# A change to a kernel

A Trainium2 kernel in Tile for eight cores. Each change is traced through the code before it is run; then its result is given, and at the end why.

## The inputs

From the reference program:

~~~python
D_MODEL = 1024
BATCH = 1
SEQ = 1024
DEPTH = 1
CHUNK = 64
N_META = 16
BLOCK = math.gcd(N_META, CHUNK)
N_MIXERS = 2
N_LAYERS_A = (DEPTH + N_MIXERS - 1) // N_MIXERS
N_LAYERS_B = DEPTH // N_MIXERS
EPS = 1e-6
D_FF = 2816
A_HEADS = 8
A_DK = D_MODEL // 2 // A_HEADS
A_DV = D_MODEL // A_HEADS
A_CONV = 4
A_QK = A_HEADS * A_DK
A_V = A_HEADS * A_DV
A_COLS = 2 * A_QK + 2 * A_V + 2 * A_HEADS
B_HEADS = 8
B_DK = 128
B_DV = D_MODEL // B_HEADS
B_F = B_HEADS * B_DK
B_I = B_HEADS * B_DV
B_COLS = 2 * B_F + 2 * B_I
kernel_name = 'hybrid_mlstm_hgrn2_macaron_trunk'
_drawn_inputs = setup_float32
def setup_float32(seed: int = 0) -> dict:
    key = jax.random.key(0)
    ks = jax.random.split(key, 16)
    f32 = jnp.float32
    x = jax.random.normal(ks[0], (BATCH, SEQ, D_MODEL), f32)
    meta_tokens = jax.random.normal(ks[1], (N_META, D_MODEL), f32)
    norm_gains = 1.0 + 0.1 * jax.random.normal(ks[2], (DEPTH, 6, D_MODEL), f32)
    ffn_w_in = jax.random.normal(ks[3], (DEPTH, 2, D_MODEL, 2 * D_FF), f32) * D_MODEL ** -0.5
    ffn_w_out = jax.random.normal(ks[4], (DEPTH, 2, D_FF, D_MODEL), f32) * D_FF ** -0.5
    a_w_in = jax.random.normal(ks[5], (N_LAYERS_A, D_MODEL, A_COLS), f32) * D_MODEL ** -0.5
    a_conv_w = jax.random.normal(ks[6], (N_LAYERS_A, A_CONV, 2 * A_QK), f32) * A_CONV ** -0.5
    a_conv_b = 0.01 * jax.random.normal(ks[7], (N_LAYERS_A, 2 * A_QK), f32)
    i_bias = 0.1 * jax.random.normal(ks[8], (N_LAYERS_A, A_HEADS), f32)
    f_bias_a = jnp.linspace(3.0, 6.0, A_HEADS, dtype=f32)[None, :] + 0.1 * jax.random.normal(ks[9], (N_LAYERS_A, A_HEADS), f32)
    a_gate_b = jnp.concatenate([i_bias, f_bias_a], axis=-1)
    a_w_out = jax.random.normal(ks[10], (N_LAYERS_A, A_V, D_MODEL), f32) * A_V ** -0.5
    b_w_in = jax.random.normal(ks[11], (N_LAYERS_B, D_MODEL, B_COLS), f32) * D_MODEL ** -0.5
    b_f_bias = 0.1 * jax.random.normal(ks[12], (N_LAYERS_B, B_F), f32)
    b_lb_raw = 0.5 * jax.random.normal(ks[13], (DEPTH, B_F), f32)
    b_g_norm = 1.0 + 0.1 * jax.random.normal(ks[14], (N_LAYERS_B, B_I), f32)
    b_w_out = jax.random.normal(ks[15], (N_LAYERS_B, B_I, D_MODEL), f32) * B_I ** -0.5
    return {'x': x, 'meta_tokens': meta_tokens, 'norm_gains': norm_gains, 'ffn_w_in': ffn_w_in,
            'ffn_w_out': ffn_w_out, 'a_w_in': a_w_in, 'a_conv_w': a_conv_w, 'a_conv_b': a_conv_b,
            'a_gate_b': a_gate_b, 'a_w_out': a_w_out, 'b_w_in': b_w_in, 'b_f_bias': b_f_bias,
            'b_lb_raw': b_lb_raw, 'b_g_norm': b_g_norm, 'b_w_out': b_w_out}
def setup_float32(seed=0):
    import zlib
    import numpy as np
    out = dict(_drawn_inputs(seed))
    spreads = {}
    factors = {'a_conv_b': 3.946}
    for name, (base, spread) in spreads.items():
        noise = np.random.default_rng([zlib.crc32(name.encode()), seed]).standard_normal(out[name].shape)
        drawn = base * np.exp(spread * noise) if base else spread * noise
        out[name] = __import__('jax').numpy.asarray(drawn.astype(out[name].dtype))
    for name, factor in factors.items():
        out[name] = (out[name] * factor).astype(out[name].dtype)
    return out
def setup_inputs():
    return {k: jnp.asarray(v).astype(jnp.bfloat16) for k, v in setup_float32(0).items()}
~~~

## The kernel

This version passes the check below. Parts that the changes do not touch are left out, as marked.

~~~python
import contextlib
import math
from concourse import mybir
import concourse.bass as bass
from concourse.libnrt import ArmIdentity
from concourse.replica_groups import get_dma_mask_from_physical
BF = mybir.dt.bfloat16
F32 = mybir.dt.float32
AF = mybir.ActivationFunctionType
ALU = mybir.AluOpType
ET = mybir.EngineType
GROUPS = [list(range(8))]
D = 1024
EPS = 1e-6
KSCALE = 8.0
NEG = -1.0e30
def core_at(arm, logical):
    return next(a.pa for a in (ArmIdentity(k, n=512) for k in range(512))
                if a.logical == logical and a.node_id_4 == arm.node_id_4)
def target(arm):
    return core_at(arm, arm.logical - arm.logical % 8)
def input_shard_spec():
    return {}
def bc(ap, axis, n):
    v = ap.unsqueeze(axis)
    shape = list(v.shape)
    shape[axis] = n
    return v.to_broadcast(shape)
def kernel(tc, ins, outs):
# ... lines 30 to 33 left out
    MT = [128, 128, 96]
    stack = contextlib.ExitStack()
    with stack:
        wp = stack.enter_context(tc.sbuf_pool(name="wp", bufs=1))
        cp = stack.enter_context(tc.sbuf_pool(name="cp", bufs=1))
        actp = stack.enter_context(tc.sbuf_pool(name="actp", bufs=1))
        work = stack.enter_context(tc.sbuf_pool(name="work", bufs=2))
        pp = stack.enter_context(tc.psum_pool(name="pp", bufs=8))
        def bank(name):
            return pp.tile([128, 512], F32, name=name, tag="bank")
        pid = nc.sync.partition_id()
        manual = contextlib.ExitStack()
        manual.enter_context(tc.manual_schedule(engines={ET.PE, ET.Activation, ET.DVE, ET.Pool}))
        ident = cp.tile([128, 128], BF, name="ident")
        identf = cp.tile([128, 128], F32, name="identf")
        ones_d = cp.tile([128, 128], BF, name="ones_d")
        ones_2d = cp.tile([128, 128], BF, name="ones_2d")
        onesf = cp.tile([128, 128], F32, name="onesf")
        eps = cp.tile([128, 1], F32, name="eps")
        mhalf = cp.tile([128, 1], F32, name="mhalf")
        tiny = cp.tile([128, 1], F32, name="tiny")
        logk = cp.tile([128, 1], F32, name="logk")
# ... lines 56 to 66 left out
        NR = [8, 8, 6]
        recv = [actp.tile([128, NR[m], 130], BF, name=f"recv{m}") for m in range(3)]
        zr = actp.tile([8, 2, 130], F32, name="zr")
        zq = actp.tile([128, 8, 130], BF, name="zq")
        vr = actp.tile([128, 8, 130], BF, name="vr")
        yr = actp.tile([128, 8, 128], BF, name="yr")
        GN = 98
        sstack = stack.enter_context(contextlib.ExitStack())
        sp_ = sstack.enter_context(tc.sbuf_pool(name="startup", bufs=1))
        ug = sp_.tile([128, 8, GN], BF, name="ug")
        gat = [sp_.tile([128, 8, 4 * GN], BF, name=f"gat{i}") for i in range(2)]
        stack_cc = stack.enter_context(contextlib.ExitStack())
        cc = stack_cc.enter_context(tc.collective(
            replica_groups=GROUPS, shared_outs=[b[:] for b in (*recv, zr, zq, vr, yr, *gat)], sems=9))
        def exchange(i, dst, src, pattern="R p S f -> S p R f", repeat=None):
            how = {"repeat": repeat} if repeat else {"rearrange": pattern}
            inc = cc.remote_dma_broadcast_einops(dst, src, remote_sem=cc.sems[i], **how)
            cc.wait_inc(cc.sems[i], inc, acquire=[dst])
        def warm(n):
            w = bank("warm")
            for _ in range(n):
                nc.tensor.matmul(w[:, 0:128], lhsT=ones_d[:], rhs=ones_d[:], start=True, stop=True, skip_group_check=True)
        warm(20)
        win0 = sp_.tile([128, 8, 2, 352], BF, name="win0")
        def xtile(name, n=128):
            return sp_.tile([128, 1024], BF, name=name, tag="xt", bufs=5)
        xt = [xtile("x0"), xtile("x1")]
        BN = [256, 4 * GN, 4 * GN]
        u1T = sp_.tile([128, 8, 256], BF, name="u1T")
# ... lines 96 to 98 left out
        graw = sp_.tile([48, 128], BF, name="graw")
        for t in range(2):
            nc.sync.dma_start(out=xt[t][:], in_=x[128 * t:128 * t + 128, :])
        nc.scalar.dma_start(out=graw[:], in_=ins["norm_gains"][0].rearrange("i (k p) -> (i k) p", p=128))
        nc.sync.dma_start(out=xg[0:96], in_=x.rearrange("(o r) d -> o r d", r=128)[2:8, bass.ds(pid * 16, 16)])
        nc.sync.dma_start(out=xg[96:98], in_=meta[bass.ds(pid * 2, 2), :])
        wsrc = ins["ffn_w_in"][0, 0].rearrange("(k p) (h f) -> p k h f", p=128, h=2)
        for k in range(4):
            for h in range(2):
                nc.sync.dma_start(out=win0[:, 2 * k:2 * k + 2, h],
                                  in_=wsrc[:, 2 * k:2 * k + 2, h, bass.ds(pid * 352, 352)])
        nc.sync.dma_start(out=xo[:], in_=x[bass.ds(pid * 128, 128), :])
        cw = cp.tile([5, 128], BF, name="cw")
        gb = cp.tile([8, 2], BF, name="gb")
        small = [(xom[0:2], meta[bass.ds(pid * 2, 2), :])]
        for g in range(2):
            small.append((gb[:, g:g + 1], ins["a_gate_b"][0, bass.ds(pid + 8 * g, 1)].partition_broadcast(8)))
        for half in range(2):
            sl = bass.ds(pid * 64 + 512 * half, 64)
            small.append((cw[0:4, 64 * half:64 * half + 64], ins["a_conv_w"][0, :, sl]))
            small.append((cw[4:5, 64 * half:64 * half + 64], ins["a_conv_b"][0:1, sl]))
        wgr = cp.tile([128, 8, 16], BF, name="wgr")
        aw = ins["a_w_in"][0].rearrange("(k p) f -> p k f", p=128)
        nc.sync.dma_start(out=wgr[:], in_=aw[:, :, 3072:3088])
        NW = 23
        last, gate = [], []
        def wload(dst, src):
            i = nc.sync.dma_start(out=dst, in_=src)
            last.append(i)
            if gate:
                tc.add_manual_dep(
                    i.ins, gate.pop().ins.name,
                    mybir.DependencyInfo(mybir.DependencyClass.Sync, mybir.DependencyReason.DATA), reason="gate")
            depth = 4 if 40 < len(last) < 73 else 5
            if len(last) > depth:
                tc.add_manual_dep(
                    i.ins, last[-1 - depth].ins.name,
                    mybir.DependencyInfo(mybir.DependencyClass.Sync, mybir.DependencyReason.DATA), reason="depth")
        def unit(name):
            return wp.tile([128, 2048], BF, name=name, tag="W", bufs=NW)
        wout1 = [[None] * 4 for _ in range(3)]
        src1 = ins["ffn_w_out"][0, 0].rearrange("(r f) d -> f r d", r=8)
        src1b = ins["ffn_w_out"][0, 0].rearrange("(r f) d -> r f d", r=8)
        for m in range(3):
            for q in range(NR[m] // 2):
                w = unit(f"wo1_{m}_{q}")[:].rearrange("p (r d) -> p r d", r=2)
                wout1[m][q] = w
                for r in range(2):
                    if m < 2:
                        wload(w[:, r], src1[128 * m:128 * m + 128, 2 * q + r])
                    else:
                        f0 = 256 + 16 * (2 * q + r)
                        wload(w[:, r], src1b[:, f0:f0 + 16])
                    if small:
                        nc.sync.dma_start(out=small[0][0], in_=small[0][1])
                        small.pop(0)
        ain = []
        for c in range(12):
            w = unit(f"ain{c}")[:].rearrange("p (k f) -> p k f", k=8)
            ain.append(w)
            for hf in range(2):
                wload(w[:, 4 * hf:4 * hf + 4], aw[:, 4 * hf:4 * hf + 4, 256 * c:256 * c + 256])
        g5 = cp.tile([128, 1024], BF, name="g5")
        nc.sync.dma_start(out=g5[:], in_=ins["norm_gains"][0, 5].partition_broadcast(128))
        aout = []
        aov = ins["a_w_out"][0].rearrange("(k p) d -> p k d", p=128)
        for q in range(4):
            w = unit(f"aout{q}")[:].rearrange("p (k d) -> p k d", k=2)
            aout.append(w)
            for j in range(2):
                wload(w[:, j], aov[:, 2 * q + j])
        win2, wout2 = {}, []
        src2 = ins["ffn_w_in"][0, 1].rearrange("(k p) (h f) -> p k h f", p=128, h=2)
        src3 = ins["ffn_w_out"][0, 1].rearrange("(f p) d -> p f d", p=128)
        def load_win2(p, qs=range(2)):
            for q in qs:
                w = unit(f"wi2_{p}_{q}")[:].rearrange("p (k h f) -> p k h f", k=4, h=2)
                win2.setdefault(p, []).append(w)
                for h in range(2):
                    wload(w[:, :, h], src2[:, 4 * q:4 * q + 4, h, 256 * p:256 * p + 256])
        def load_wout2(p):
            w = unit(f"wo2_{p}")[:].rearrange("p (f d) -> p f d", f=2)
            wout2.append(w)
            for j in range(2):
                wload(w[:, j], src3[:, 2 * p + j])
        units2 = []
        for p in range(13):
            if p < 11:
                units2 += [lambda p=p, q=q: load_win2(p, (q,)) for q in range(2)]
            if p >= 2:
                units2.append(lambda p=p: load_wout2(p - 2))
        for u in units2[:8]:
            u()
        gT = cp.tile([128, 6, 8], F32, name="gT")
        g1h = cp.tile([128, 8], F32, name="g1h")
# ... lines 194 to 196 left out
        def gains():
            nc.vector.tensor_copy(gT[:].rearrange("p a b -> p (a b)"), gpsb[:, 0:48])
            nc.vector.tensor_scalar(g1h[:], gT[:, 1], 0.5, None, ALU.mult)
            nc.vector.tensor_scalar(gT[:, 0], gT[:, 0], math.sqrt(D), None, ALU.mult)
        def norm_a(src, n, split=0):
            ss = work.tile([128, 2], F32, name="ss", bufs=9)
            rs = work.tile([128, 1], F32, name="rs", bufs=9)
            if split:
                sq = work.tile([128, 1024], BF, name="sq", bufs=1)
                nc.scalar.activation(sq[:n, 0:split], src[:, 0:split], AF.Square, accum_out=ss[:n, 0:1])
            if split < 1024:
                sqd = work.tile([128, 1024], BF, name="sqd", tag="xs", bufs=3)
                nc.vector.scalar_tensor_tensor(sqd[:n, split:1024], src[:, split:1024], 1.0, src[:, split:1024],
                                               ALU.mult, ALU.mult, accum_out=ss[:n, 1:2])
            if 0 < split < 1024:
# ... lines 212 to 218 left out
        def scale(t, src, n):
            xs[t] = work.tile([128, 1024], BF, name="xs", tag="xs", bufs=3)
            nc.vector.tensor_scalar(xs[t][:n], src, rs[t][:n], None, ALU.mult)
        def trans(t, n):
            tp = bank("tp")
            tps[t] = tp[:].bitcast(BF).rearrange("p (k t) -> p k t", k=8)
            for k in range(8):
                nc.tensor.transpose(tps[t][:, k, 0:n], xs[t][:n, 128 * k:128 * k + 128], ident[:n, :n])
        def evac(t, k0=0, k1=8):
            nc.vector.tensor_copy(u1T[:, k0:k1, 128 * t:128 * t + 128], tps[t][:, k0:k1])
        def fold(k):
            nc.vector.tensor_scalar(win0[:, k], win0[:, k], gT[:, 0, k:k + 1], None, ALU.mult)
        acts = [actp.tile([128, 8, 130], BF, name=f"act{m}", tag=f"act{m}") for m in range(3)]
        def piece_mm(m, b, pg, pu, k):
            M = MT[m]
            rhs = u1T[:, k] if b == 0 else gat[k // 4][:, 4 * b - 4:4 * b, GN * (k % 4):GN * (k % 4) + GN]
            for h, ps in ((0, pg), (1, pu)):
                nc.tensor.matmul(ps[:M, 0:BN[b]], lhsT=win0[:, k, h, 128 * m:128 * m + M], rhs=rhs,
                                 start=(k == 0), stop=(k == 7))
        def piece_ev(m, b, pg, pu):
            M = MT[m]
            sg = work.tile([128, 512], BF, name="sg", bufs=3)
# ... lines 241 to 255 left out
        def b0_mm(k):
            for m in range(3):
                piece_mm(m, 0, *b0[m], k)
# ... lines 259 to 295 left out
        xoT = cp.tile([128, 8, 130], BF, name="xoT")
# ... lines 297 to 306 left out
        def prep_res(n):
            rg = work.tile([128, 8, 130], BF, name="rg", tag="rg", bufs=1)
            rsq = work.tile([128, 8, 130], BF, name="rsq", tag="rsq", bufs=1)
            return rg, rsq
        def res_sum(rsq, n):
            sp = bank("sa")
            for d in range(8):
                nc.tensor.matmul(sp[:, 0:n], lhsT=ones_d[:], rhs=rsq[:, d, 0:n], start=(d == 0), stop=(d == 7))
            A = work.tile([128, 130], F32, name="A", tag="A", bufs=2)
            return A, lambda: nc.vector.tensor_scalar(A[:, 0:n], sp[:, 0:n], EPS, None, ALU.add)
        YG = [(0, 2), (2, 4), (4, 6), (6, 7), (7, 8)]
        DY = [(j, d - a) for j, (a, b) in enumerate(YG) for d in range(a, b)]
        def post_norm(mm, ybanks, gy, gu, res, rg, A, n, name):
            ysq = work.tile([128, 8, 130], BF, name="ysq", bufs=1)
            yg = work.tile([128, 8, 130], BF, name="yg", bufs=1)
            yx = work.tile([128, 8, 130], BF, name="yx", bufs=1)
            ygq = work.tile([128, 8, 130], BF, name="ygq", bufs=1)
            ygg = work.tile([128, 8, 130], BF, name="ygg", bufs=1)
            sp = bank("sums")
            sq = bank("sumq")
            def sumq(j):
                for d in range(*YG[j]):
                    nc.tensor.matmul(sq[:, 0:n], lhsT=ones_d[:], rhs=ysq[:, d, 0:n],
                                     start=(d == 0), stop=(d == 7), skip_group_check=True)
            def sums(j):
                for i, (st, src) in enumerate(((ones_2d, yx), (ones_d, ygq))):
                    for d in range(*YG[j]):
                        nc.tensor.matmul(sp[:, n * i:n * i + n], lhsT=st[:], rhs=src[:, d, 0:n],
                                         start=(d == 0 and i == 0), stop=(d == 7), skip_group_check=True)
            t = work.tile([128, 8, 130], BF, name="tt", bufs=1)
            ln = work.tile([128, 130], F32, name="ln")
            w = work.tile([128, 130], BF, name="w")
            r = work.tile([128, 130], BF, name="r")
            tq = work.tile([128, 130], F32, name="tq")
            last = len(YG) - 1
            def sl(j):
                return slice(*YG[j])
            def first(j):
                d0, d1 = YG[j]
                v = ybanks[j][:, 0:(d1 - d0) * n].rearrange("p (d t) -> p d t", t=n)
                nc.scalar.activation(ysq[:, sl(j), 0:n], v, AF.Square)
                nc.vector.tensor_tensor(yg[:, sl(j), 0:n], v, bc(gy[:, sl(j)], 2, n), ALU.mult)
            def second(j):
                if j == last:
                    nc.vector.tensor_tensor(ygq[:, sl(j), 0:n], yg[:, sl(j), 0:n], yg[:, sl(j), 0:n], ALU.mult)
                else:
                    nc.scalar.activation(ygq[:, sl(j), 0:n], yg[:, sl(j), 0:n], AF.Square)
                nc.vector.tensor_tensor(yx[:, sl(j), 0:n], yg[:, sl(j), 0:n], res[:, sl(j)], ALU.mult)
                nc.gpsimd.tensor_tensor(ygg[:, sl(j), 0:n], yg[:, sl(j), 0:n], bc(gu[:, sl(j)], 2, n), ALU.mult)
# ... lines 356 to 373 left out
            def tmul(eng, d0, d1):
                eng.tensor_tensor(t[:, d0:d1, 0:n], rg[:, d0:d1, 0:n], bc(w[:, 0:n], 1, d1 - d0), ALU.mult)
            def tadd(eng, d0, d1):
                eng.tensor_tensor(t[:, d0:d1, 0:n], t[:, d0:d1, 0:n], ygg[:, d0:d1, 0:n], ALU.add)
            s2 = work.tile([128, 130], F32, name="s2")
# ... lines 379 to 390 left out
            ln2 = work.tile([128, 130], F32, name="ln2")
            rho = cp.tile([128, n], BF, name="rho" + name)
# ... lines 393 to 395 left out
            rr = work.tile([128, 130], F32, name="rr")
            nc.scalar.activation(rr[:, 0:n], ln[:, 0:n], AF.Exp, scale=-1.0)
            h = cp.tile([128, 8, n], BF, name="h" + name)
            def h_fn():
                nc.vector.tensor_tensor(h[:], yg[:, :, 0:n], bc(r[:, 0:n], 1, 8), ALU.mult)
                nc.vector.tensor_tensor(h[:], h[:], res, ALU.add)
                A = work.tile([128, 130], F32, name="A", tag="A", bufs=2)
                nc.vector.tensor_tensor(A[:, 0:n], s2[:, 0:n], rr[:, 0:n], ALU.mult)
                return h, A
            return (h_fn, t, rho)
        sstack.close()
        mstack = stack.enter_context(contextlib.ExitStack())
        mx = mstack.enter_context(tc.sbuf_pool(name="mx", bufs=1, reuse_waits="tile"))
        cmask = mx.tile([128, 128], BF, name="cmask")
        nc.gpsimd.memset(cmask[:], 0.0)
        nc.gpsimd.affine_select(cmask[:], cmask[:], [[1, 128]], ALU.is_ge, -NEG, base=0, channel_multiplier=-1)
        sup = mx.tile([128, 128], F32, name="sup")
        nc.gpsimd.memset(sup[:], 1.0)
        nc.gpsimd.affine_select(sup[:], sup[:], [[1, 128]], ALU.is_gt, 0.0, base=0, channel_multiplier=-1)
        sel8 = mx.tile([128, 8, 128], BF, name="sel8")
        nc.vector.tensor_copy(sel8[:], bc(identf[:, 0:8], 2, 128))
        def padded(name, cols, dt, rows=0):
            t = mx.tile([128, cols], dt, name=name)
            nc.gpsimd.memset(t[rows:128] if rows else t[:], 0.0)
            return t
# ... lines 421 to 436 left out
        gbf = mx.tile([8, 2], F32, name="gbf")
        nc.vector.tensor_copy(gbf[:], gb[:])
        zero8 = mx.tile([128, 130], F32, name="zero8")
# ... lines 440 to 443 left out
        cwc = mx.tile([128, 5], F32, name="cwc")
        nc.vector.tensor_copy(cwc[:], cwpb[:, 0:5])
        cdiag = mx.tile([128, 4, 128], BF, name="cdiag")
        for j in range(4):
            nc.vector.tensor_scalar(cdiag[:, j], ident[:], cwc[:, j:j + 1], None, ALU.mult)
        v1 = mx.tile([128, 8, 129], BF, name="v1")
# ... lines 450 to 452 left out
        z = mx.tile([128, 3 + 16 + 1024], BF, name="z")
        nc.vector.memset(z[:, 0:3], 0.0)
        yb = [bank(f"yb{j}") for j in range(len(YG))]
        def out1_mm(m, r, d):
            nc.tensor.matmul(
                yb[DY[d][0]][:, 130 * DY[d][1]:130 * DY[d][1] + 130],
                lhsT=wout1[m][r // 2][:, r % 2, 128 * d:128 * d + 128], rhs=recv[m][:, r],
                start=(m == 0 and r == 0 and DY[d][1] == 0), stop=(m == 2 and r == NR[2] - 1), skip_group_check=True)
# ... lines 461 to 471 left out
        def out1_last(j):
            for r in range(NR[2]):
                for d in range(*YG[j]):
                    out1_mm(2, r, d)
        h1_fn, t1, rho1 = post_norm(out1_last, yb, g1h, gT[:, 2], xoT[:], rg, A1, 130, "1")
        u2 = cp.tile([128, 8, 130], BF, name="u2")
        zg = mx.tile([16, 130], F32, name="zg")
        def gates():
            zg_ps = bank("zg")
            for k in range(8):
                nc.tensor.matmul(zg_ps[:, 0:130], lhsT=wg[:, k], rhs=t1[:, k], start=(k == 0), stop=(k == 7))
            nc.vector.tensor_tensor(zg[:], zg_ps[0:16, 0:130], rho1[0:16], ALU.mult)
            exchange(3, zr[:], zg[:], "R (S g) f -> S R g f")
        def proj(dst_ps, c0, j, n, u=u2):
            for k in range(8):
                nc.tensor.matmul(dst_ps, lhsT=ain[c0 + j // 2][:, k, 128 * (j % 2):128 * (j % 2) + 128],
                                 rhs=u[:, k, 0:n], start=(k == 0 and j % 2 == 0), stop=(k == 7), skip_group_check=True)
        gi = mx.tile([8, 130], F32, name="gi")
        gf = mx.tile([8, 130], F32, name="gf")
        ga = mx.tile([8, 130], F32, name="ga")
        lf = mx.tile([8, 130], F32, name="lf")
        bl = blz[0:8]
        al = mx.tile([8, 130], F32, name="al")
        cl = mx.tile([8, 130], F32, name="cl")
        ap = apz[0:8]
        mb = mbz[0:8]
        off = mx.tile([8, 2], F32, name="off")
        cx = mx.tile([8, 2], F32, name="cx")
        am = amz[0:8, 0:16].rearrange("p (a b) -> p a b", b=2)
        dg = dgz[0:8].rearrange("p (a b) -> p a b", b=8)
        Es = mx.tile([128, 16], F32, name="Es")
        Ej = mx.tile([8, 8], F32, name="Ej")
        Ec = mx.tile([8, 1], F32, name="Ec")
        Mr = Mrz[0:8]
        Gr = Grz[0:8]
        col = mx.tile([128, 8], F32, name="col")
        amc = mx.tile([16, 1], F32, name="amc")
        ws = mx.tile([128, 8], F32, name="ws")
        wsm = mx.tile([16, 1], F32, name="wsm")
        dec = mx.tile([128, 8], F32, name="dec")
        Gc = mx.tile([128, 8], BF, name="Gc")
        emm = mx.tile([128, 8], F32, name="emm")
        W = mx.tile([128, 8, 128], BF, name="W")
        G = mx.tile([64, 8, 128], BF, name="G")
        id8 = identf[0:8, 0:8]
        E = Es[:, 7:16]
        def copy(eng, dst, src):
            if eng is nc.scalar:
                nc.scalar.activation(dst, src, AF.Copy)
            else:
                eng.tensor_copy(dst, src)
        zs = actp.tile([128, 8, 130], BF, name="zs", tag="act0")
        def qk_mm(b, u):
            ps = bank("qk")
            def mm(k):
                for jj in range(2):
                    j = 2 * b + jj
                    nc.tensor.matmul(ps[:, 130 * jj:130 * jj + 130], lhsT=ain[j // 2][:, k, 128 * (j % 2):128 * (j % 2) + 128],
                                     rhs=u[:, k], start=(k == 0 and jj == 0), stop=(k == 7), skip_group_check=True)
            return ps, mm
        def qk_all(b, u):
            ps, mm = qk_mm(b, u)
            for k in range(8):
                mm(k)
            return ps
        def qk_ev(b, ps, scaled):
            po = 64 * (b // 2)
            h0 = 4 * (b % 2)
            for odd in range(2):
                hs = slice(64 * odd, 64 * odd + 64)
                src = ps[hs, 0:260].rearrange("p (j t) -> p j t", t=130)
                dst = zs[po:po + 64, h0 + odd:h0 + odd + 3:2]
                if scaled:
                    nc.vector.tensor_tensor(dst, src, bc(rho1[hs], 1, 2), ALU.mult)
                else:
                    copy(nc.scalar, dst, src)
        qraw = mx.tile([128, 260], BF, name="qraw")
        def qk_ev_pool(b):
            po = 64 * (b // 2)
            h0 = 4 * (b % 2)
            for odd in range(2):
                hs = slice(64 * odd, 64 * odd + 64)
                nc.gpsimd.tensor_tensor(zs[po:po + 64, h0 + odd:h0 + odd + 3:2], qraw[hs].rearrange("p (j t) -> p j t", t=130),
                                        bc(rho1[hs], 1, 2), ALU.mult)
        vs = actp.tile([128, 8, 130], BF, name="vs", tag="act1")
        def v_part(b, eng, mid=lambda: None):
            ps = bank("vp")
            for jj in range(2):
                proj(ps[:, 130 * jj:130 * jj + 130], 4, 2 * b + jj, 130)
                if jj == 0:
                    mid()
            copy(eng, vs[:, 2 * b:2 * b + 2], ps[:, 0:260].rearrange("p (j t) -> p j t", t=130))
# ... lines 564 to 596 left out
        def off_mm():
            nc.tensor.matmul(offp[0:8, 1:2], lhsT=sup[0:8, 0:8], rhs=bl[:, 127:128], start=True, stop=False, skip_group_check=True)
            nc.tensor.matmul(offp[0:8, 1:2], lhsT=onesf[0:8, 0:8], rhs=bl[:, 129:130], start=False, stop=True, skip_group_check=True)
            nc.tensor.matmul(offp[0:8, 0:1], lhsT=sup[0:8, 0:8], rhs=bl[:, 129:130], start=False, stop=True, skip_group_check=True)
# ... lines 601 to 628 left out
        for hf in range(2):
            nc.gpsimd.tensor_copy(z[:, 19 + 512 * hf:531 + 512 * hf].rearrange("p (r t) -> p r t", r=4), zq[:, 4 * hf:4 * hf + 4, 0:128])
        exchange(5, vr[:], vs[:])
        mps = []
        def w_mask(hf):
            mp = bank("mp")
            mps.append(mp)
            nc.tensor.matmul(mp[:], lhsT=ident[:], rhs=bc(cmask[:], 1, 4), start=True, stop=False, skip_group_check=True)
        def w_mm(hf):
            for c in range(4):
                nc.tensor.matmul(mps[hf][:, 128 * c:128 * c + 128], lhsT=sel8[:, 4 * hf + c], rhs=Mrz[:],
                                 start=False, stop=True, skip_group_check=True)
        def w_exp(hf, cs=range(4)):
            for c in cs:
                nc.scalar.activation(W[:, 4 * hf + c], mps[hf][:, 128 * c:128 * c + 128], AF.Exp, scale=-1.0,
                                     bias=col[:, 4 * hf + c:4 * hf + c + 1])
# ... lines 645 to 648 left out
        def conv(dst_ps, n, t0):
            for j in range(4):
                nc.tensor.matmul(dst_ps, lhsT=cdiag[:, j], rhs=z[:, t0 + j:t0 + j + n], start=(j == 0), stop=(j == 3))
        sgo = actp.tile([128, 8, 128], BF, name="sgo", tag="sgo")
        ogs = {}
        def og_half(j):
            b, jj = divmod(j, 2)
            if b not in ogs:
                ogs[b] = bank("og")
            proj(ogs[b][:, 128 * jj:128 * jj + 128], 8, j, 128)
        def og_ev(b):
            nc.scalar.activation(sgo[:, 2 * b:2 * b + 2].rearrange("p a t -> p (a t)"), ogs[b][:, 0:256], AF.Tanh, scale=0.5)
# ... lines 661 to 673 left out
        for hf in range(2):
# ... lines 675 to 684 left out
        kw = mx.tile([128, 8, 64], BF, name="kw")
        kwm = kwmz[0:16, 0:64]
        PT = mx.tile([128, 8, 128], BF, name="PT")
        S = [mx.tile([64, 129], F32, name=f"S{c}") for c in range(8)]
# ... lines 689 to 696 left out
        sps = []
        def kt_part(hf):
            for c in range(4):
                i = 4 * hf + c
                nc.tensor.transpose(ktps[hf][:, 128 * c:128 * c + 128], kT[:, 16 + 128 * i:144 + 128 * i], ident[:])
        def kw_part(hf):
            hs = slice(4 * hf, 4 * hf + 4)
            nc.vector.tensor_tensor(kw[:, hs], ktps[hf][:, 0:512].rearrange("p (c f) -> p c f", c=4)[:, :, 0:64], bc(ws[:, hs], 2, 64), ALU.mult)
        def vt_part(hf):
            for c in range(4 * hf, 4 * hf + 4):
                nc.tensor.transpose(vtp[:, 128 * c:128 * c + 128], vr[:, c, 0:128], ident[:])
        def v1_part(hf, eng):
            copy(eng, v1[:, 4 * hf:4 * hf + 4, 0:128], vtp[:, 512 * hf:512 * hf + 512].rearrange("p (c f) -> p c f", c=4))
        def score(hf):
            sp = bank("sp")
            for c in range(4 * hf, 4 * hf + 4):
                nc.tensor.matmul(sp[:, 128 * (c % 4):128 * (c % 4) + 128], lhsT=kT[:, 16 + 128 * c:144 + 128 * c], rhs=qTv[:, c],
                                 start=(c % 4 == 0), stop=True, skip_group_check=True)
            return sp
        spb = mx.tile([128, 4, 128], BF, name="spb")
        def sp_ev():
            nc.scalar.activation(spb[:].rearrange("p c t -> p (c t)"), sps[0][:], AF.Copy)
        def pt_part0(c):
            nc.gpsimd.tensor_tensor(PT[:, c:c + 2], spb[:, c:c + 2], W[:, c:c + 2], ALU.mult)
        def pt_part1(c):
            nc.vector.tensor_tensor(PT[:, c:c + 2], sps[1][:, 128 * (c - 4):128 * (c - 2)].rearrange("p (c t) -> p c t", c=2),
                                    W[:, c:c + 2], ALU.mult)
        def qg_part(hf):
            hs = slice(4 * hf, 4 * hf + 4)
            nc.gpsimd.tensor_tensor(qg[:, hs], qT[:, hs], G[:, hs], ALU.mult)
        def dview(c, rows=64):
            if c in (-1, 6):
                o = 128 if c < 0 else 257
                return mt[0:rows, o:o + 129]
            return dps[c // 3][0:rows, 129 * (c % 3):129 * (c % 3) + 129]
        def delta(c):
            if c in (0, 3):
                dps.append(bank("dp"))
            lhsT, rhs = (kwmz[:], vmz[:]) if c < 0 else (kw[:, c:c + 2].rearrange("p a f -> p (a f)"), v1[:, c])
            nc.tensor.matmul(dview(c, 128), lhsT=lhsT, rhs=rhs, start=(c in (-1, 0, 3)), stop=True, skip_group_check=True)
        def state(c):
            last = c == 7
            dst = Sb[:, c] if last else S[c][:]
            if c == 0:
                nc.vector.tensor_copy(dst, dview(-1))
            else:
                nc.vector.scalar_tensor_tensor(dst, S[c - 1][:], dec[0:64, c - 1:c], dview(c - 1), ALU.mult, ALU.add)
        def state_b(c, eng=nc.scalar):
            copy(eng, Sb[:, c], S[c][:])
# ... lines 746 to 793 left out
        yT = actp.tile([128, 8, 128], BF, name="yT", tag="act0")
        ytok = mx.tile([128, 8, 128], BF, name="ytok")
        den = mx.tile([128, 8], F32, name="den")
# ... lines 797 to 825 left out
        def out_tp(g):
            c0, c1 = grp[g]
            ytpb = bank("ytp")[:].bitcast(BF).rearrange("p (c t) -> p c t", c=8)
            for c in range(c0, c1):
                nc.tensor.transpose(ytpb[:, c], ytok[:, c], ident[:])
            if g == 1:
                yt_last.append(nc.scalar.activation(yT[:, c0:c1], ytpb[:, c0:c1], AF.Copy))
            else:
                nc.vector.tensor_copy(yT[:, c0:c1], ytpb[:, c0:c1])
# ... lines 835 to 863 left out
        def sig(b):
            bs = slice(2 * b, 2 * b + 2)
            (nc.gpsimd if b == 3 else nc.vector).tensor_scalar(sgo[:, bs], sgo[:, bs], 0.5, 0.5, ALU.mult, ALU.add)
# ... lines 867 to 870 left out
        mstack.close()
        fx = stack.enter_context(tc.sbuf_pool(name="fx", bufs=1, reuse_waits="tile"))
        nc.scalar.preload_act_table_set("natural_log_exp_and_others")
        yo = actp.tile([128, 8, 128], BF, name="yo", tag="act1")
# ... lines 875 to 877 left out
        def out_proj(j):
            for k in range(8):
                for d in range(*YG[j]):
                    o = 128 * DY[d][1]
                    nc.tensor.matmul(ob[j][:, o:o + 128], lhsT=aout[k // 2][:, k % 2, 128 * d:128 * d + 128],
                                     rhs=yo[:, k], start=(k == 0 and o == 0), stop=(k == 7), skip_group_check=True)
        h2_fn, t3, rho3 = post_norm(out_proj, ob, gT[:, 3], gT[:, 4], h1[:, :, 0:128], rg, A2, 128, "2")
        nc.scalar.preload_act_table_set("silu_and_others")
        h2, _ = h2_fn()
        act2 = fx.tile([128, 22, 128], BF, name="act2")
        y2 = [bank("y2a"), bank("y2b"), bank("y2c")]
        YC = [slice(0, 512), slice(512, 768), slice(768, 1024)]
        def in2(p):
            pg, pu = bank("pg2"), bank("pu2")
            for k in range(8):
                for f in range(2):
                    for h, ps in ((0, pg), (1, pu)):
                        nc.tensor.matmul(ps[:, 128 * f:128 * f + 128], lhsT=win2[p][k // 4][:, k % 4, h, 128 * f:128 * f + 128],
                                         rhs=t3[:, k, 0:128], start=(k == 0 and f == 0), stop=(k == 7), skip_group_check=True)
            gr = work.tile([128, 2, 128], BF, name="gr")
            ur = work.tile([128, 2, 128], BF, name="ur")
            rho = bc(rho3[:], 1, 2)
            nc.vector.tensor_tensor(gr[:], pg[:, 0:256].rearrange("p (f t) -> p f t", f=2), rho, ALU.mult)
            nc.vector.tensor_tensor(ur[:], pu[:, 0:256].rearrange("p (f t) -> p f t", f=2), rho, ALU.mult)
            nc.scalar.activation(gr[:], gr[:], AF.Silu)
            nc.vector.tensor_tensor(act2[:, 2 * p:2 * p + 2], gr[:], ur[:], ALU.mult)
        def out2(p, banks=range(3)):
            for b in banks:
                for f in range(2):
                    nc.tensor.matmul(y2[b][:, 0:YC[b].stop - YC[b].start], lhsT=act2[:, 2 * p + f], rhs=wout2[p][:, f, YC[b]],
                                     start=(p == 0 and f == 0), stop=(p == 10 and f == 1))
        h2t = fx.tile([128, 1024], BF, name="h2t")
        fa = [fx.tile([128, 1024], BF, name=f"fa{r}") for r in range(7)]
        for f in fa:
            nc.gpsimd.memset(f[:], 0.0)
        stack_cc.close()
        cc2 = stack.enter_context(tc.collective(replica_groups=GROUPS, shared_outs=[f[:] for f in fa], sems=14))
        nc.vector.tensor_scalar(g5[:], g5[:], 0.5, None, ALU.mult)
        for p in range(11):
            in2(p)
            if p == 2:
                h2p = bank("h2p")
                h2pb = h2p[:].bitcast(BF)
                for k in range(8):
                    nc.tensor.transpose(h2pb[:, 128 * k:128 * k + 128], h2[:, k], ident[:])
                nc.vector.tensor_copy(h2t[:], h2pb)
            if p >= 2:
                out2(p - 2)
        nc.scalar.preload_act_table_set("natural_log_exp_and_others")
        for b in range(3):
            out2(9, (b,))
            out2(10, (b,))
        ss2 = fx.tile([128, 3], F32, name="ss2")
        rs2 = fx.tile([128, 1], F32, name="rs2")
        fin = fx.tile([128, 1024], BF, name="fin")
        y5 = fx.tile([128, 1024], BF, name="y5")
        def fin_sq(b):
            n = YC[b].stop - YC[b].start
            sq = work.tile([128, 1024], BF, name="sq", bufs=1)
            nc.scalar.activation(sq[:, 0:n], y2[b][:, 0:n], AF.Square, accum_out=ss2[:, b:b + 1])
        def fin_y5(b):
            nc.vector.tensor_tensor(y5[:, YC[b]], y2[b][:, 0:YC[b].stop - YC[b].start], g5[:, YC[b]], ALU.mult)
        fin_sq(0)
        fin_y5(0)
        fin_sq(1)
        fin_y5(1)
        fin_sq(2)
        nc.vector.reduce_sum(rs2[:], ss2[:], axis=mybir.AxisListType.X)
        nc.scalar.activation(rs2[:], rs2[:], AF.Ln, scale=1.0 / D, bias=eps[:])
        nc.scalar.activation(rs2[:], rs2[:], AF.Exp, scale=-0.5)
        fin_y5(2)
        sl = [slice(0, 640), slice(640, 1024)]
        nc.vector.tensor_scalar(fin[:, sl[0]], y5[:, sl[0]], rs2[:], None, ALU.mult)
        nc.scalar.activation(fin[:, sl[1]], y5[:, sl[1]], AF.Copy, scale=rs2[:])
        for hf in range(2):
            nc.vector.tensor_tensor(fin[:, sl[hf]], fin[:, sl[hf]], h2t[:, sl[hf]], ALU.add)
        ranks = range(1, 8)
        for arm in tc.SwitchCoreId([ET.Pool]):
            rank = arm.logical % 8
            if rank:
                to = target(arm)
                for i in range(2):
                    cc2.remote_dma(fa[rank - 1][:, sl[i]], fin[:, sl[i]], remote_sem=cc2.sems[7 * i + rank - 1], pid=to.pnc,
                                   routing_id=to.rid, dma_engine_mask=get_dma_mask_from_physical(arm.pa.phys, to.phys))
            else:
                cc2.wait_entry_barrier(synchronizes=[f[:] for f in fa])
                for i in range(2):
                    for r in ranks:
                        mask = get_dma_mask_from_physical(core_at(arm, arm.logical + r).phys, arm.pa.phys)
                        cc2.wait_inc(cc2.sems[7 * i + r - 1], mask.bit_count(), acquire=[fa[r - 1][:, sl[i]]])
        for i in range(2):
            nc.sync.dma_start(out=out[0:128, sl[i]], in_=fin[:, sl[i]])
        for i in range(2):
            for r in ranks:
                (nc.scalar if r % 2 else nc.sync).dma_start(out=out[128 * r:128 * r + 128, sl[i]], in_=fa[r - 1][:, sl[i]])
        manual.close()
~~~

## The check

Each version is built for the chip and then run in the instruction-level simulator with its race detector on. The run must end, and the outputs must be finite and agree with the reference within bounds. A version can fail by a data race, a semaphore race, a deadlock, NaN or inf, wrong values, a read of memory that it has not written, or a refusal by the build. The simulator fills memory that was never written with NaN and refuses most reads of bytes that still belong to an earlier tile. Tile gives a tile its slot at its first write; tiles of one tag take their slots in the order in which the code first writes them, while other ready work may be reordered; a deadlock over slots is found when the kernel is built. The race detector takes semaphore waits and drains, with what follows from them, as order. Queue order serves between TensorE's matmuls and transposes, except in the row-tile case below; on another engine it does not order a compute instruction's write after an earlier compute instruction's read, whatever the distance. It also counts as data races, when nothing orders them, two engines on one PSUM bank and 32-partition quadrant, reads included; two matmuls from different row tiles of one tiling mode into one bank and quadrant; and two Pool instructions in which different Q7 cores both read or both write the same 16 partitions, the cores being counted from each operand's start partition. A wait on an engine's compute instruction covers its earlier compute instructions. Most reads of SBUF or PSUM bytes last written under another tensor's name are refused, padding included.

## Change 1, to the kernel above

~~~diff
--- before.py
+++ after.py
@@ -120,7 +120,7 @@
         wgr = cp.tile([128, 8, 16], BF, name="wgr")
         aw = ins["a_w_in"][0].rearrange("(k p) f -> p k f", p=128)
         nc.sync.dma_start(out=wgr[:], in_=aw[:, :, 3072:3088])
-        NW = 23
+        NW = 18
         last, gate = [], []
         def wload(dst, src):
             i = nc.sync.dma_start(out=dst, in_=src)
@@ -158,8 +158,9 @@
             ain.append(w)
             for hf in range(2):
                 wload(w[:, 4 * hf:4 * hf + 4], aw[:, 4 * hf:4 * hf + 4, 256 * c:256 * c + 256])
-        g5 = cp.tile([128, 1024], BF, name="g5")
-        nc.sync.dma_start(out=g5[:], in_=ins["norm_gains"][0, 5].partition_broadcast(128))
+        dq = bass.ds(pid % 4 * 256, 256)
+        g5 = cp.tile([128, 256], BF, name="g5")
+        nc.sync.dma_start(out=g5[:], in_=ins["norm_gains"][0, 5, dq].partition_broadcast(128))
         aout = []
         aov = ins["a_w_out"][0].rearrange("(k p) d -> p k d", p=128)
         for q in range(4):
@@ -176,17 +177,16 @@
                 win2.setdefault(p, []).append(w)
                 for h in range(2):
                     wload(w[:, :, h], src2[:, 4 * q:4 * q + 4, h, 256 * p:256 * p + 256])
-        def load_wout2(p):
-            w = unit(f"wo2_{p}")[:].rearrange("p (f d) -> p f d", f=2)
+        def load_wout2(q):
+            n = min(8, 22 - 8 * q)
+            w = unit(f"wo2_{q}")[:].rearrange("p (f d) -> p f d", f=8)
             wout2.append(w)
-            for j in range(2):
-                wload(w[:, j], src3[:, 2 * p + j])
+            wload(w[:, 0:n], src3[:, 8 * q:8 * q + n, dq])
         units2 = []
-        for p in range(13):
-            if p < 11:
-                units2 += [lambda p=p, q=q: load_win2(p, (q,)) for q in range(2)]
-            if p >= 2:
-                units2.append(lambda p=p: load_wout2(p - 2))
+        for p in range(11):
+            units2 += [lambda p=p, q=q: load_win2(p, (q,)) for q in range(2)]
+            if p >= 8:
+                units2.append(lambda p=p: load_wout2(p - 8))
         for u in units2[:8]:
             u()
         gT = cp.tile([128, 6, 8], F32, name="gT")
@@ -884,9 +884,12 @@
         h2_fn, t3, rho3 = post_norm(out_proj, ob, gT[:, 3], gT[:, 4], h1[:, :, 0:128], rg, A2, 128, "2")
         nc.scalar.preload_act_table_set("silu_and_others")
         h2, _ = h2_fn()
-        act2 = fx.tile([128, 22, 128], BF, name="act2")
-        y2 = [bank("y2a"), bank("y2b"), bank("y2c")]
-        YC = [slice(0, 512), slice(512, 768), slice(768, 1024)]
+        PF = [(0, 3), (3, 6), (6, 9), (9, 11)]
+        act2 = [fx.tile([128, 2 * (b - a), 128], BF, name=f"act2_{a}") for a, b in PF]
+        actq = [fx.tile([128, 4, 2 * (b - a), 128], BF, name=f"actq{a}") for a, b in PF]
+        YW = 129
+        ybuf = [fx.tile([128, 2, 4, YW], F32, name=f"ybuf{a}") for a in range(4)]
+        hbuf = [fx.tile([128, 2, 1024], BF, name=f"hbuf{a}") for a in range(4)]
         def in2(p):
             pg, pu = bank("pg2"), bank("pu2")
             for k in range(8):
@@ -900,19 +903,41 @@
             nc.vector.tensor_tensor(gr[:], pg[:, 0:256].rearrange("p (f t) -> p f t", f=2), rho, ALU.mult)
             nc.vector.tensor_tensor(ur[:], pu[:, 0:256].rearrange("p (f t) -> p f t", f=2), rho, ALU.mult)
             nc.scalar.activation(gr[:], gr[:], AF.Silu)
-            nc.vector.tensor_tensor(act2[:, 2 * p:2 * p + 2], gr[:], ur[:], ALU.mult)
-        def out2(p, banks=range(3)):
-            for b in banks:
-                for f in range(2):
-                    nc.tensor.matmul(y2[b][:, 0:YC[b].stop - YC[b].start], lhsT=act2[:, 2 * p + f], rhs=wout2[p][:, f, YC[b]],
-                                     start=(p == 0 and f == 0), stop=(p == 10 and f == 1))
-        h2t = fx.tile([128, 1024], BF, name="h2t")
-        fa = [fx.tile([128, 1024], BF, name=f"fa{r}") for r in range(7)]
-        for f in fa:
-            nc.gpsimd.memset(f[:], 0.0)
+            i = min(p // 3, 3)
+            f = 2 * (p - PF[i][0])
+            nc.vector.tensor_tensor(act2[i][:, f:f + 2], gr[:], ur[:], ALU.mult)
+        h2t = actp.tile([128, 1024], BF, name="h2t", tag="act0")
+        for a in range(4):
+            nc.gpsimd.memset(hbuf[a][:], 0.0)
+            nc.vector.memset(ybuf[a][:], 0.0)
         stack_cc.close()
-        cc2 = stack.enter_context(tc.collective(replica_groups=GROUPS, shared_outs=[f[:] for f in fa], sems=14))
-        nc.vector.tensor_scalar(g5[:], g5[:], 0.5, None, ALU.mult)
+        shared = [b[:] for b in (*actq, *ybuf, *hbuf)]
+        cc2 = stack.enter_context(tc.collective(replica_groups=GROUPS, shared_outs=shared, sems=9))
+        def send(arm, to, dst, src, sem):
+            cc2.remote_dma(dst, src, remote_sem=sem, pid=to.pnc, routing_id=to.rid,
+                           dma_engine_mask=get_dma_mask_from_physical(arm.pa.phys, to.phys))
+        def lanes(arm, ranks):
+            base = arm.logical - arm.logical % 8
+            return sum(get_dma_mask_from_physical(core_at(arm, base + r).phys, arm.pa.phys).bit_count() for r in ranks)
+        def arms():
+            for arm in tc.SwitchCoreId([ET.Pool]):
+                rank = arm.logical % 8
+                yield arm, rank, arm.logical - rank
+        def quad_send(i):
+            for arm, rank, base in arms():
+                for j in range(1, 4):
+                    send(arm, core_at(arm, base + (rank ^ j)), actq[i][:, rank % 4], act2[i][:], cc2.sems[i])
+                nc.gpsimd.tensor_copy(actq[i][:, rank % 4], act2[i][:])
+        def quad_wait(i):
+            for arm, rank, base in arms():
+                cc2.wait_inc(cc2.sems[i], lanes(arm, [rank ^ j for j in range(1, 4)]), acquire=[actq[i][:]])
+        def to_root(sem, dst, src, acquire):
+            for arm, rank, base in arms():
+                if rank:
+                    send(arm, target(arm), dst(rank), src, sem)
+                else:
+                    nc.gpsimd.tensor_copy(dst(0), src)
+                    cc2.wait_inc(sem, lanes(arm, range(1, 8)), acquire=acquire)
         for p in range(11):
             in2(p)
             if p == 2:
@@ -921,53 +946,68 @@
                 for k in range(8):
                     nc.tensor.transpose(h2pb[:, 128 * k:128 * k + 128], h2[:, k], ident[:])
                 nc.vector.tensor_copy(h2t[:], h2pb)
-            if p >= 2:
-                out2(p - 2)
+                quad_send(0)
+            if p == 5:
+                quad_send(1)
+                quad_wait(0)
+            if p == 8:
+                quad_send(2)
+                quad_wait(1)
+        quad_send(3)
+        quad_wait(2)
         nc.scalar.preload_act_table_set("natural_log_exp_and_others")
-        for b in range(3):
-            out2(9, (b,))
-            out2(10, (b,))
-        ss2 = fx.tile([128, 3], F32, name="ss2")
-        rs2 = fx.tile([128, 1], F32, name="rs2")
-        fin = fx.tile([128, 1024], BF, name="fin")
-        y5 = fx.tile([128, 1024], BF, name="y5")
-        def fin_sq(b):
-            n = YC[b].stop - YC[b].start
+        y2 = [bank(f"y2{a}") for a in range(4)]
+        def out2(a, i):
+            f0, f1 = (2 * f for f in PF[i])
+            for f in range(f0, f1):
+                nc.tensor.matmul(y2[a][:, 0:256], lhsT=actq[i][:, a, f - f0], rhs=wout2[f // 8][:, f % 8],
+                                 start=(f == 0), stop=(f == 21))
+        yb = [fx.tile([128, YW], F32, name=f"yb{a}") for a in range(4)]
+        def send_y(a):
             sq = work.tile([128, 1024], BF, name="sq", bufs=1)
-            nc.scalar.activation(sq[:, 0:n], y2[b][:, 0:n], AF.Square, accum_out=ss2[:, b:b + 1])
-        def fin_y5(b):
-            nc.vector.tensor_tensor(y5[:, YC[b]], y2[b][:, 0:YC[b].stop - YC[b].start], g5[:, YC[b]], ALU.mult)
-        fin_sq(0)
-        fin_y5(0)
-        fin_sq(1)
-        fin_y5(1)
-        fin_sq(2)
-        nc.vector.reduce_sum(rs2[:], ss2[:], axis=mybir.AxisListType.X)
-        nc.scalar.activation(rs2[:], rs2[:], AF.Ln, scale=1.0 / D, bias=eps[:])
-        nc.scalar.activation(rs2[:], rs2[:], AF.Exp, scale=-0.5)
-        fin_y5(2)
-        sl = [slice(0, 640), slice(640, 1024)]
-        nc.vector.tensor_scalar(fin[:, sl[0]], y5[:, sl[0]], rs2[:], None, ALU.mult)
-        nc.scalar.activation(fin[:, sl[1]], y5[:, sl[1]], AF.Copy, scale=rs2[:])
-        for hf in range(2):
-            nc.vector.tensor_tensor(fin[:, sl[hf]], fin[:, sl[hf]], h2t[:, sl[hf]], ALU.add)
-        ranks = range(1, 8)
-        for arm in tc.SwitchCoreId([ET.Pool]):
-            rank = arm.logical % 8
+            nc.scalar.activation(sq[:, 0:256], y2[a][:, 0:256], AF.Square,
+                                 accum_out=yb[a][:, YW - 1:YW])
+            nc.vector.scalar_tensor_tensor(yb[a][:].bitcast(BF)[:, 0:256], y2[a][:, 0:256], 0.5, g5[:], ALU.mult, ALU.mult)
+            to_root(cc2.sems[5 + a], lambda r: ybuf[a][:, r // 4, r % 4], yb[a][:], [ybuf[a][:]])
+        def finish(a):
+            rs2 = fx.tile([128, 2], F32, name="rs2", bufs=2)
+            yv = ybuf[a][:].rearrange("p q s c -> p (q s c)").bitcast(BF).rearrange("p (q s c) -> p q s c", q=2, s=4)
+            nc.vector.reduce_sum(rs2[:], ybuf[a][:, :, :, YW - 1], axis=mybir.AxisListType.X)
+            nc.scalar.activation(rs2[:], rs2[:], AF.Ln, scale=1.0 / D, bias=eps[:])
+            nc.scalar.activation(rs2[:], rs2[:], AF.Exp, scale=-0.5)
+            for q in range(2):
+                fin = fx.tile([128, 1024], BF, name="fin", bufs=2)
+                fv = fin[:].rearrange("p (s c) -> p s c", s=4)
+                if q == 0:
+                    nc.vector.tensor_scalar(fv, yv[:, q, :, 0:256], rs2[:, q:q + 1], None, ALU.mult)
+                else:
+                    nc.scalar.activation(fv, yv[:, q, :, 0:256], AF.Copy, scale=rs2[:, q:q + 1])
+                nc.vector.tensor_tensor(hbuf[a][:, q], hbuf[a][:, q], fin[:], ALU.add)
+                r = 128 * (4 * q + a)
+                (nc.scalar if q else nc.sync).dma_start(out=out[r:r + 128, :], in_=hbuf[a][:, q])
+        for i in range(3):
+            out2(0, i)
+        for i in range(3):
+            out2(1, i)
+        quad_wait(3)
+        for arm, rank, base in arms():
             if rank:
-                to = target(arm)
-                for i in range(2):
-                    cc2.remote_dma(fa[rank - 1][:, sl[i]], fin[:, sl[i]], remote_sem=cc2.sems[7 * i + rank - 1], pid=to.pnc,
-                                   routing_id=to.rid, dma_engine_mask=get_dma_mask_from_physical(arm.pa.phys, to.phys))
+                send(arm, target(arm), hbuf[rank % 4][:, rank // 4], h2t[:], cc2.sems[4])
             else:
-                cc2.wait_entry_barrier(synchronizes=[f[:] for f in fa])
-                for i in range(2):
-                    for r in ranks:
-                        mask = get_dma_mask_from_physical(core_at(arm, arm.logical + r).phys, arm.pa.phys)
-                        cc2.wait_inc(cc2.sems[7 * i + r - 1], mask.bit_count(), acquire=[fa[r - 1][:, sl[i]]])
-        for i in range(2):
-            nc.sync.dma_start(out=out[0:128, sl[i]], in_=fin[:, sl[i]])
-        for i in range(2):
-            for r in ranks:
-                (nc.scalar if r % 2 else nc.sync).dma_start(out=out[128 * r:128 * r + 128, sl[i]], in_=fa[r - 1][:, sl[i]])
+                nc.gpsimd.tensor_copy(hbuf[0][:, 0], h2t[:])
+                cc2.wait_inc(cc2.sems[4], lanes(arm, range(1, 8)), acquire=[h[:] for h in hbuf])
+        out2(0, 3)
+        send_y(0)
+        out2(1, 3)
+        send_y(1)
+        finish(0)
+        for i in range(4):
+            out2(2, i)
+        send_y(2)
+        finish(1)
+        for i in range(4):
+            out2(3, i)
+        send_y(3)
+        finish(2)
+        finish(3)
         manual.close()
~~~

### Trace

1. The hunks in order.
 - `NW = 23` becomes 18: tag "W", 4096 B per slot.
 - `g5` shrinks to [128, 256], loaded at `dq = bass.ds(pid % 4 * 256, 256)`.
 - `load_wout2` makes 3 units of up to eight f-blocks by 256 columns; `units2` drops from 33 to 25 entries.
 - `act2` splits in four; `actq`, `ybuf`, `hbuf` are new, and `y2` becomes four banks.
 - `h2t` moves to actp tag "act0"; `fa` goes; `cc2` has 9 semaphores.
 - The tail becomes quad sends, `out2` per token block, sends to the root and `finish`; `wait_entry_barrier` goes.

2. Slots of "W". Units 0-10 are wo1, 11-22 ain, 23-26 aout, 27-42 win2 p0..p7, 43-44 p8, 45 wo2_0, 46-47 p9, 48 wo2_1, 49-50 p10, 51 wo2_2. With 18 slots, unit 18 (ain7) needs one wo1 release. The wo1 readers, `out1_mm`, come before the first use of ain7. Unit 27 needs ten releases, all wo1. Unit 35 (p4 q0) needs 18, reaching ain6, used in the mixer. Unit 49 needs 32 releases, through unit 31 (p2 q0); `in2(2)` precedes `in2(10)`. Unit 51 needs releases through 33 (p3 q0). Every release precedes the need on TensorE, and `wload` adds edges only to earlier loads, apart from `gate`. The code that fills `gate` and consumes `units2[8:]` is left out. No cycle appears in what is printed.

3. Second weights. `w` is viewed as [128, 8, 256], n = 8, 8, 6. `out2` reads `wout2[f // 8][:, f % 8]`; f=0 gives (0,0), f=11 gives (1,3), f=21 gives (2,5), the last block loaded. The two unloaded blocks of unit 2 are never read. `pid % 4 * 256` is at most 768, ending at 1024. In bounds.

4. `in2` indices. p=0: i=0, f=0. p=5: i=1, f=4, columns 4:6 of 6. p=10: i=3, f=2, columns 2:4 of 4. In `out2(a, 3)`, f runs 18..21 and f-f0 0..3. All of `act2` is written before each `quad_send`: send 0 after p=2, 1 after 5, 2 after 8, 3 after 10.

5. Is `actq`, which has no memset, read unwritten? Rank 5 has j=1,2,3, peers 4, 7, 6, and writes its slot 1 there. Its own slot 1 is written by `nc.gpsimd.tensor_copy(actq[i][:, rank % 4], act2[i][:])`; slots 0, 3, 2 come from the peers. All four are filled on every core. `quad_wait(i)` acquires the whole tile, and i=0..3 are all waited before the matmuls that use them; `quad_wait(3)` precedes `out2(0, 3)`.

6. Semaphores. `sems[0..3]` serve quads, `sems[4]` h2t, `sems[5..8]` y: nine in all. Each is waited once per core, for the sum of its senders' lanes; `lanes` takes sender-to-receiver masks, as `send` does. No subset of increments reaches the total, so no wait is met early.

7. Entry barrier. The old root called `wait_entry_barrier` but sent nothing; the old senders had only `remote_dma`, with no printed explicit wait. Now every core, root included, sends in `quad_send(0)` first. Could a peer's write land before a memset? `hbuf` and `ybuf` are memset before the collective opens and are listed in `shared`, as `fa` was; the ybuf memsets are on VectorE, a different engine. Any h2t or y write follows three quad exchanges. Whether the opening waits on VectorE memsets is builder behaviour not printed; the same list carries the tiles, so nothing printed breaks it.

8. `actq` overlays old mx bytes. A peer's first send needs its `in2(2)`, which needs the mixer results of every head through the earlier exchange. Most mx reads on the receiver lie before that exchange, and Pool issues its `hbuf` memsets before opening. An unordered old read is not visible, though middle lines are left out.

9. PSUM. `y2[0..3]` are first written in the order 0, 1, 2, 3; eight slots cover four of these plus draining pg2/pu2. Groups 0 and 1 are interleaved, but in different banks, so one group's start does not clear the other's bits. The Square on ScalarE and the `scalar_tensor_tensor` on VectorE both read `y2[a]`; the accesses are inside Tile's tracking of one tensor and so serialise.

10. Packing of y. `yb[a]` has 129 fp32 words: 256 bf16 fill words 0..127, and `accum_out` fills word 128. All bytes are written before the send. Operands: one PSUM input, one SBUF input, an immediate 0.5, an SBUF output; legal. Pool's `tensor_copy(dst(0), src)` is SBUF to SBUF and fp32 to fp32; finite bf16 in the upper half keeps the packed words finite.

11. `finish`. `yv` becomes [128, 2, 4, 258] bf16 and columns 0:256 are used. `reduce_sum` takes [128, 2, 4] to [128, 2] in fp32. Rank r's y goes to [r//4, r%4], which is quad and column quarter; block a of quad q is rank 4q+a, matching `r = 128 * (4 * q + a)` and the h2t slot `hbuf[rank % 4][:, rank // 4]`. The factor 0.5 formerly on g5 is in the new operation. Non-root cores read zeros from memset: Ln(eps) is finite.

12. `h2t` in "act0": 2048 B against 2080 B for `zs`; it waits for `yT` to be released, earlier in the data flow. It is wholly written by the copy from `h2pb`. No same-name problem arises from the new `yb`: `out1_mm` has long since run.

13. Space. fx: act2 5632, actq 22528, ybuf 16512, hbuf 16384, yb about 2176, fin 4096, rs2 64: 67392 B. wp 73728. Visible cp about 12032, actp about 21280, work about 38208. Sum about 212640 B against about 208 KiB. Left-out tiles would count too, and the exact limit and padding are not printed; the Trainium skill's SBUF page says only about 208 KiB usable. The total cannot be completed, so a refusal for space remains a real possibility without being shown.

14. ScalarE table order: the natural-log set is preloaded after the last Silu and serves Square, Ln, Exp and Copy. Rotation of `fin` and `rs2` over two slots frees each after its last reader, with no circular wait.

15. Weighing: no printed line yields a race, a cycle or a wrong index. The riskiest new access is the peers' write into `actq`; its reads are closed by `cc2.wait_inc(cc2.sems[i], lanes(...), acquire=[actq[i][:]])` with the Pool copy for the own slot. The space total is the main doubt, and the overlay in step 8 the second. The forecast is a pass.

Verdict before the run: it passes the check (chance of passing: 64 in 100).

### Result

The version passed the check.

## Why change 1 passed

A near version produced NaN or inf:

~~~text
concourse.bass_interp.WorkerFailure: Worker process crashed during simulation: 1 (exit code 1), 3 (exit code 1), 4 (exit code 1), 6 (exit code 1), 7 (exit code 1), 8 (exit code 1)
Worker 1 raised bass_rust.NonfiniteError: yb1_11956 has 3 nan elements, 0.009084302325581396%
(The other workers' errors are in this exception's `raised`, and on stderr.)
~~~

From that version to this one:

~~~diff
--- before.py
+++ after.py
@@ -888,6 +888,6 @@
         act2 = [fx.tile([128, 2 * (b - a), 128], BF, name=f"act2_{a}") for a, b in PF]
         actq = [fx.tile([128, 4, 2 * (b - a), 128], BF, name=f"actq{a}") for a, b in PF]
-        YW = 258
-        ybuf = [fx.tile([128, 2, 4, YW], BF, name=f"ybuf{a}") for a in range(4)]
+        YW = 129
+        ybuf = [fx.tile([128, 2, 4, YW], F32, name=f"ybuf{a}") for a in range(4)]
         hbuf = [fx.tile([128, 2, 1024], BF, name=f"hbuf{a}") for a in range(4)]
         def in2(p):
@@ -963,15 +963,15 @@
                 nc.tensor.matmul(y2[a][:, 0:256], lhsT=actq[i][:, a, f - f0], rhs=wout2[f // 8][:, f % 8],
                                  start=(f == 0), stop=(f == 21))
-        yb = [fx.tile([128, YW], BF, name=f"yb{a}") for a in range(4)]
+        yb = [fx.tile([128, YW], F32, name=f"yb{a}") for a in range(4)]
         def send_y(a):
             sq = work.tile([128, 1024], BF, name="sq", bufs=1)
             nc.scalar.activation(sq[:, 0:256], y2[a][:, 0:256], AF.Square,
-                                 accum_out=yb[a][:].bitcast(F32)[:, YW // 2 - 1:YW // 2])
-            nc.vector.scalar_tensor_tensor(yb[a][:, 0:256], y2[a][:, 0:256], 0.5, g5[:], ALU.mult, ALU.mult)
+                                 accum_out=yb[a][:, YW - 1:YW])
+            nc.vector.scalar_tensor_tensor(yb[a][:].bitcast(BF)[:, 0:256], y2[a][:, 0:256], 0.5, g5[:], ALU.mult, ALU.mult)
             to_root(cc2.sems[5 + a], lambda r: ybuf[a][:, r // 4, r % 4], yb[a][:], [ybuf[a][:]])
         def finish(a):
             rs2 = fx.tile([128, 2], F32, name="rs2", bufs=2)
-            ssv = ybuf[a][:].rearrange("p q s c -> p (q s c)").bitcast(F32).rearrange("p (q s c) -> p q s c", q=2, s=4)
-            nc.vector.reduce_sum(rs2[:], ssv[:, :, :, YW // 2 - 1], axis=mybir.AxisListType.X)
+            yv = ybuf[a][:].rearrange("p q s c -> p (q s c)").bitcast(BF).rearrange("p (q s c) -> p q s c", q=2, s=4)
+            nc.vector.reduce_sum(rs2[:], ybuf[a][:, :, :, YW - 1], axis=mybir.AxisListType.X)
             nc.scalar.activation(rs2[:], rs2[:], AF.Ln, scale=1.0 / D, bias=eps[:])
             nc.scalar.activation(rs2[:], rs2[:], AF.Exp, scale=-0.5)
@@ -980,7 +980,7 @@
                 fv = fin[:].rearrange("p (s c) -> p s c", s=4)
                 if q == 0:
-                    nc.vector.tensor_scalar(fv, ybuf[a][:, q, :, 0:256], rs2[:, q:q + 1], None, ALU.mult)
+                    nc.vector.tensor_scalar(fv, yv[:, q, :, 0:256], rs2[:, q:q + 1], None, ALU.mult)
                 else:
-                    nc.scalar.activation(fv, ybuf[a][:, q, :, 0:256], AF.Copy, scale=rs2[:, q:q + 1])
+                    nc.scalar.activation(fv, yv[:, q, :, 0:256], AF.Copy, scale=rs2[:, q:q + 1])
                 nc.vector.tensor_tensor(hbuf[a][:, q], hbuf[a][:, q], fin[:], ALU.add)
                 r = 128 * (4 * q + a)
~~~

The riskiest place is the packed payload: 256 bf16 products and one fp32 sum of squares in one row. The code declares `yb` as `[128, YW], F32` with `YW = 129`, lets `accum_out=yb[a][:, YW - 1:YW]` fill word 128 as a real fp32, and writes the products through `yb[a][:].bitcast(BF)[:, 0:256]` into words 0 to 127. Read as fp32, a word of two bf16 values has the upper value's exponent, so finite products give finite words.

The near version declared `yb` as `[128, YW], BF` with `YW = 258`. The message says "yb1_11956 has 3 nan elements, 0.009084302325581396%", and 3/(128 × 258) is exactly that share, so the checker counted in bf16, the dtype of the view `yb[a][:]`, which takes no bitcast. The low half of an fp32 sum is arbitrary mantissa bits and can be a bf16 NaN pattern; products and sum themselves need not be bad.

The deciding rule is a finiteness check on each operand read, in the dtype of the view through which it is read; the message and its arithmetic agree with it. The instruction is not named; likely it is a use of `yb` in `to_root`, its send or root copy. `ybuf` receives the rows of `yb[a][:]` unchanged, so its declaration changed to match, and `finish` now takes bf16 through `yv`.

On a chip. No chip run of this version is shown, and a pass in the simulator leaves that open.

The trace in hindsight. The forecast was right. Step 10 decided it, closing the packing with "finite bf16 in the upper half keeps the packed words finite"; step 15 ranked another access as riskiest.

Step 6 is false: "Each is waited once per core". `sems[0..3]` are announced on every core, `sems[4..8]` only in rank 0's arm.

Step 7 is false: "Any h2t or y write follows three quad exchanges". A y send needs all four, through the `actq` matmuls. The h2t send needs none received, since `wait_inc` holds no engine, and `rank ^ j` keeps ranks 4 to 7 away from rank 0. What orders those writes after the root's memsets is not printed.

Step 8 rested on left-out lines, step 2 partly. The pass settles for this build the space doubt of step 13, and shows no reported race for steps 7 and 8.

To carry over. When a tile packs bf16 data beside an fp32 value and the checker tests finiteness in the dtype of each view read, check that every element a read covers is finite in that view's dtype; here reading the whole row as fp32 and only the products as bf16 is safe, while reading the whole row as bf16 exposes raw mantissa bits.
